# A change to a kernel

A Trainium2 kernel in raw Bass. Each change is traced through the code before it is run; then its result is given, and at the end why.

## The inputs

From the reference program:

~~~python
D_MODEL = 1024
BATCH = 1
SEQ = 256
DEPTH = 1
N_MOD = 6
EPS = 1e-6
GM_CHUNK = 128
GM_HEAD = 128
GM_GROUPS = D_MODEL // GM_HEAD
GM_WIDTH = GM_GROUPS * GM_HEAD
SSM_INNER = 2 * D_MODEL
SSM_HEAD_DIM = 64
SSM_HEADS = SSM_INNER // SSM_HEAD_DIM
SSM_GROUPS = 8
SSM_STATE = 128
SSM_CONV = 4
SSM_CHUNK = 128
CONV_DIM = SSM_INNER + 2 * SSM_GROUPS * SSM_STATE
D_FF = 4 * D_MODEL
IN_SIZES = (GM_WIDTH, GM_WIDTH, SSM_INNER, CONV_DIM, SSM_HEADS, D_MODEL, D_MODEL)
IN_WIDTH = sum(IN_SIZES)
MOBA_HEAD_DIM = 64
MOBA_HEADS = (D_MODEL // 2) // MOBA_HEAD_DIM
MOBA_WIDTH = MOBA_HEADS * MOBA_HEAD_DIM
MOBA_BLOCK = 256
MOBA_TOPK = 3
Q_BLOCK = 128
GLA_HEADS = 4
GLA_VAL_DIM = (D_MODEL // 2) // GLA_HEADS
GLA_KEY_DIM = GLA_VAL_DIM // 2
GLA_VWIDTH = GLA_HEADS * GLA_VAL_DIM
GLA_KWIDTH = GLA_HEADS * GLA_KEY_DIM
GLA_GATE_RANK = 16
GLA_GATE_TAU = 16.0
GLA_CHUNK = 64
MIX_WIDTH = MOBA_WIDTH + GLA_VWIDTH
D_FF_2 = 256 * ((8 * D_MODEL // 3 + 255) // 256)
CONV_WIDTH = 3
def setup_inputs(seed=0):
    out = dict(first_inputs(seed))
    for name, value in second_inputs(seed + 1).items():
        if name != "x":
            out[name + "_2"] = value
    return out
def setup_inputs(seed=0):
    import zlib
    import numpy as np
    out = dict(_drawn_inputs(seed))
    spreads = {}
    factors = {'gm_norm_w': 8.0,
     'gm_bs': 3.605,
     'conv_b': 8.0,
     'd_skip': 5.008,
     'ssm_norm_w': 4.883,
     'attn_norm_g_2': 3.033,
     'b_gate_2': 2.853,
     'gla_norm_g_2': 6.55,
     'ffn_norm_g_2': 3.97,
     'conv_b_2': 4.075,
     'final_norm_g_2': 2.848}
    for name, (base, spread) in spreads.items():
        noise = np.random.default_rng([zlib.crc32(name.encode()), seed]).standard_normal(out[name].shape)
        drawn = base * np.exp(spread * noise) if base else spread * noise
        out[name] = jnp.asarray(drawn.astype(out[name].dtype))
    for name, factor in factors.items():
        out[name] = (out[name] * factor).astype(out[name].dtype)
    return out
~~~

## The kernel

This version passes the check below. Parts that the changes do not touch are left out, as marked.

~~~python
from contextlib import ExitStack, contextmanager
import concourse.bass as bass
from concourse import mybir
ALU = mybir.AluOpType
ACT = mybir.ActivationFunctionType
AX_X = mybir.AxisListType.X
F32 = mybir.dt.float32
F32R = mybir.dt.float32r
U32 = mybir.dt.uint32
P = 128
T = 256
TT = T // P
D = 1024
KT = D // P
EPS = 1e-6
NT = 4
SLOTS = 4
GROUPS_SGU = 8
HEADS = 32
SSD_GROUPS = 8
HPG = HEADS // SSD_GROUPS
FF_TILES = 32
GLU_TILES = 22
# ... lines 24 to 30 left out
COL, NCOLS = {}, 0
for _name, _w in _WIDTHS:
    COL[_name] = NCOLS
    NCOLS += _w
STAGES = [("v", 2, 1), ("u", 2, 1), ("xbc", 8, 1), ("zg", 8, 1), ("gm", 2, 1), ("ssm", 2, 2), ("out", 2, 1),
          ("ff1", 8, 1), ("ff2", 2, 4), ("in2", 6, 1), ("out2", 2, 1), ("up", 11, 1), ("down", 2, 3)]
GROUP, _g = {}, 0
# ... lines 38 to 47 stand in the diff
UNITS = 6
# ... lines 49 to 58 stand in the diff
    def __call__(self, ins):
        self.n += 1
        ins.then_inc(self.sem, 1)
        self.eng.wait_ge(self.sem, self.base + self.n)
    @contextmanager
    def loop(self, trips, per):
        start = self.n
        with self.eng.Fori(0, trips) as i:
            self.base, self.n = i * per + start, 0
            yield i
            assert self.n == per, self.n
        self.base, self.n = 0, start + trips * per
# ... lines 71 to 75 left out
def two_blocks(nc, panels, x_t, cols_d, square_d, ws_t, bs_rows, wdt_d, wglr_d, wgu_d, rope_d, levels_d, neg_d, out):
    with ExitStack() as ctx:
        def at(name, kb, shape, dt=F32):
            return nc.alloc_sbuf_tensor_at(name, [P] + shape, dt, offset=16896 + int(kb * 1024))
        def sem(name):
            return ctx.enter_context(nc.semaphore(name))
# ... lines 82 to 88 stand in the diff
        xbc = at("xbc", 72, [32, T])
        zg = at("zg", 104, [32, T])
        u_sb = at("u_sb", 136, [KT, T])
        v_sb = at("v_sb", 144, [TT, D])
# ... lines 93 to 113 left out
        tmp_a = at("tmp_a", 160, [KT, T])
        tmp_b = at("tmp_b", 168, [KT, T])
# ... lines 116 to 144 left out
        cols = at("cols", 176, [NCOLS])
        square = at("square", 178.25, [4, P])
        ones = at("ones", 180.25, [P])
        avg_d = at("avg_d", 180.75, [P])
        avg_g = at("avg_g", 181.25, [P])
        avg_v = at("avg_v", 181.75, [P])
        modc = at("modc", 182.25, [48])
        silu_c = at("silu_c", 182.5, [8])
        eps = at("eps", 182.625, [1])
        zero8 = at("zero8", 182.6875, [8])
# ... lines 155 to 164 left out
        wglr_hi = at("wglr_hi", 192.5, [KT, 16], F32R)
        wglr_lo = at("wglr_lo", 193.5, [KT, 16], F32R)
# ... lines 167 to 175 stand in the diff
        exp_a = at("exp_a", 205, [HEADS])
        junk = at("junk", 205.25, [16])
        upto, after, ident, turn = (square[:, i, :] for i in range(4))
# ... lines 179 to 195 stand in the diff
            "convolution": "tap_act tap_dve conv_done xbc_done",
            "SSD": "stg_ok upto_ok xw_ok cin_ok t_mm cb_mm seg_mm cum_mm st_mm y_mm xdt_ok cbm_ok m_ok y_ok "
                   "btok_ok decay_ok ecum_ok state_ok",
            "gated group norm": "silu_z sig_ok g_ok g2_ok gsq_ok gs_mm gs_ok grt_ok gdiag_ok grow_mm yb_f yb_h yb0_ok yb_ok",
# ... lines 200 to 206 left out
            "a register's wait was carried (read by nobody)": "settled",
        }
        S = {n: sem(n) for line in names.values() for n in line.split()}
        def col(name, k=0, n=1):
            return cols[:, COL[name] + k:COL[name] + k + n]
        def col_at(name, k):
            return cols[:, bass.ds(k + COL[name], 1)]
        block = ctx.enter_context(nc.Block())
# ... lines 215 to 232 stand in the diff
                sp.dma_start(out[:, 2 * q:2 * q + 2, :], tmp_a[:, 2 * q:2 * q + 2, :]).then_inc(S["stored"], 16)
            sp.wait_ge(S["stored"], 4 * 16)
# ... lines 235 to 239 left out
        def flat(ap):
            return ap.rearrange("p a b -> p (a b)")
# ... lines 242 to 257 stand in the diff
            pool.wait_ge(S["sgu_in"], 32)
            nc.gpsimd.affine_select(out=wst[:], in_=wst[:], pattern=[[0, GROUPS_SGU], [1, P]], base=0,
                                    channel_multiplier=-1, compare_op=ALU.is_ge, fill=0.0).then_inc(S["ws_masked"], 1)
            def ssd_side(g, par, first=False):
                pool.wait_ge(S["y_ok"], g + 1)
# ... lines 263 to 265 left out
                nc.gpsimd.tensor_copy(stg[:, par, 3:4], xbc[:, bass.ds(g + 24, 1), :]).then_inc(S["stg_ok"], 1)
# ... lines 267 to 327 left out
        def _(act):
            def split_hi(g, s, rg=None):
                rg = landed_group(g) if rg is None else rg
                act.wait_ge(landed[s], rg * 16 + 16)
                need(act, used, g * SLOTS + (s + 1 - SLOTS))
                nc.scalar.copy(w_hi[:, s, :], raw[:, s, :]).then_inc(hi_done, 1)
            def split_all(g, rg=None):
                for s in range(SLOTS):
                    split_hi(g, s, rg)
            def evac(dst, g, par, func=ACT.Copy):
                act.wait_ge(used, g * SLOTS + SLOTS)
                if not isinstance(g, int):
                    settle(act)
                src = proj_ps[:, par].rearrange("p (n t) -> p n t", n=dst.shape[1])
                if func == ACT.Copy:
                    return nc.scalar.copy(dst, src).then_inc(evac_act, 1)
# ... lines 344 to 350 stand in the diff
                        nc.scalar.activation(tmp_a[:, k], xres[:, k], ACT.Square, scale=weight(k)).then_inc(S["sqw_done"], 1)
            def root(n, src=None):
                if src is None:
# ... lines 354 to 361 stand in the diff
            def ahead(g):
                return lambda k: split_hi(g, SLOTS - 1) if k == 3 else None
            act.wait_ge(S["cols_in"], 16)
# ... lines 365 to 386 stand in the diff
                                     accum_out=small[:, t:t + 1]).then_inc(S["v_ss"], 1)
            act.wait_ge(S["v_ss"], 2)
            nc.scalar.activation(small[:, 2:4], small[:, 0:2], ACT.Sqrt, bias=eps[:], scale=1.0 / D).then_inc(S["v_rt"], 1)
            for s in range(SLOTS):
                split_hi(GROUP["u"] + 1, s)
                if s == 0:
                    act.wait_ge(S["dt_abs"], 1)
                    nc.scalar.activation(dts[:, 5], dts[:, 4], ACT.Exp, scale=-1.0).then_inc(S["dt_exp"], 1)
# ... lines 395 to 407 left out
            def last_tap(c, acc, w, b, done):
                for nt in range(NT):
                    ins = nc.scalar.activation(acc[:, c % 2, nt], proj_ps[:, c % 2, nt * T:nt * T + T], ACT.Identity,
                                               bias=b(NT * c + nt), scale=w(NT * c + nt))
# ... lines 412 to 611 left out
            for c in range(12):
# ... lines 613 to 618 left out
                if c < 11:
                    act.wait_ge(used, (GROUP["up"] + c) * SLOTS + SLOTS)
# ... lines 621 to 628 left out
        def _(dve):
            step = Steps(dve, S["dve_step"])
            tt, ts, stt = nc.vector.tensor_tensor, nc.vector.tensor_scalar, nc.vector.scalar_tensor_tensor
            def split_lo(g, s):
                dve.wait_ge(hi_done, g * SLOTS + (s + 1))
                tt(out=w_lo[:, s, :], in0=raw[:, s, :], in1=w_hi[:, s, :].bitcast(F32), op=ALU.subtract).then_inc(taken, 1)
# ... lines 635 to 657 stand in the diff
                step(nc.vector.reciprocal(dst, stat[:, 0]))
# ... lines 659 to 670 stand in the diff
                        dve.wait_ge(S["nrm_t"], KT * a + k + 1)
                        stt(out=act_lo[:, k], in0=tmp_a[:, k], scalar=shift(k), in1=act_hi[:, k].bitcast(F32),
                            op0=ALU.add, op1=ALU.subtract).then_inc(S["nrm_lo"], 1)
                        beside(k)
# ... lines 675 to 681 left out
            def add_residual(j, par, gate=None):
                for nt in range(NT):
                    k = 4 * j + nt
                    src = proj_ps[:, par, nt * T:nt * T + T]
                    if gate is None:
                        last = tt(out=xres[:, k], in0=xres[:, k], in1=src, op=ALU.add)
                    else:
                        last = stt(out=xres[:, k], in0=src, scalar=modc[:, gate + k:gate + k + 1], in1=xres[:, k],
                                   op0=ALU.mult, op1=ALU.add)
                    last.then_inc(S["res_ok"], 1)
            nc.vector.memset(ones[:], 1.0).then_inc(S["ready"], 1)
            nc.vector.memset(avg_d[:], 1.0 / D).then_inc(S["ready"], 1)
            nc.vector.memset(avg_g[:], 1.0 / 256).then_inc(S["ready"], 1)
            nc.vector.memset(avg_v[:], 1.0 / P).then_inc(S["ready"], 1)
            nc.vector.memset(eps[:], EPS).then_inc(S["ready"], 1)
            nc.vector.memset(zero8[:], 0.0).then_inc(S["ready"], 1)
            for n, (name, credit) in enumerate((("seg_mm", 2), ("cum_mm", 1), ("ecum_ok", 1),
                                                ("state_ok", 1), ("y_ok", 2), ("gs_mm", 1), ("gs_ok", 1))):
# ... lines 700 to 728 stand in the diff
                    in1=spread(col("dt_bias", 0, HEADS), 1, TT), op=ALU.add))
            stt(out=dts[:, 4], in0=dts[:, 3], scalar=-1.0, in1=dts[:, 3], op0=ALU.mult, op1=ALU.max).then_inc(S["dt_abs"], 1)
            split_lo(u1, 0)
            dve.wait_ge(S["dt_exp"], 1)
            ts(out=dts[:, 6], in0=dts[:, 5], scalar1=1.0, scalar2=None, op0=ALU.add).then_inc(S["dt_u"], 1)
# ... lines 734 to 763 left out
            def earlier_taps(c, pair, acc, taps, w, first_tap, last_evac, tap_sem, done):
                tiles = (2 * pair, 2 * pair + 1)
                behind = (c * NT + 2 * pair) * (taps - 2)
                for n, back in enumerate(range(1, taps)):
                    for nt in tiles:
# ... lines 769 to 773 left out
                        else:
                            dve.wait_ge(tap_sem, behind + 2 * (n - 1) + nt % 2 + 1)
                        ins = stt(out=out, in0=proj_ps[:, c % 2, nt * T:nt * T + T - back], scalar=w(NT * c + nt, taps - 1 - back),
                                  in1=out, op0=ALU.mult, op1=ALU.add)
                        ins.then_inc(done if back == taps - 1 else tap_sem, 1)
# ... lines 779 to 781 left out
            for c in range(9):
                for s in range(SLOTS):
                    if c and s < 2:
                        conv_taps(c - 1, s)
                    split_lo(GROUP["xbc"] + c + 1, s)
                if c == 0:
                    dve.wait_ge(S["sgu_hi"], 1)
# ... lines 789 to 797 stand in the diff
                   in0=aux[:, 0].rearrange("p (c h d) -> p c h d", c=2, h=HPG),
                   in1=spread(dts[:, 0, :, bass.ds(g * HPG, HPG)], 3, 64), op=ALU.mult).then_inc(S["xdt_ok"], 1)
                dve.wait_ge(S["btok_ok"], g + 1)
                tt(out=cbm[:], in0=aux[:, 1, 0:2 * P].rearrange("p (c i) -> p c i", c=2), in1=spread(upto, 1, 2),
                   op=ALU.mult).then_inc(S["cbm_ok"], 1)
                mod_panel_of(1)
                for c in range(2):
                    mod_panel_of(2 + c)
                    dve.wait_ge(S["decay_ok"], g * 2 + (c + 1))
                    dve.wait_ge(S["cbm_ok"], g + 1)
                    tt(out=decay[:, c], in0=decay[:, c], in1=spread(cbm[:, c], 1, HPG), op=ALU.mult).then_inc(S["m_ok"], 1)
                for s in range(SLOTS):
                    split_lo(g + (GROUP["zg"] + 2), s)
                dve.wait_ge(S["y_mm"], g + 1)
                for pair in range(2):
                    last_y = stt(out=xbc[:, bass.ds(g * 2 + pair, 1), :].rearrange("p a t -> p (a t)"), in0=stg[:, par, pair],
# ... lines 814 to 831 stand in the diff
                tt(out=zg[:, 16 + 4 * j:20 + 4 * j], in0=zg[:, 16 + 4 * j:20 + 4 * j],
                   in1=proj_ps[:, j].rearrange("p (n t) -> p n t", n=NT), op=ALU.mult).then_inc(evac_dve, 1)
            dve.wait_ge(S["grt_ok"], 1)
            step(nc.vector.reciprocal(g_stat[:, 1], g_stat[:, 1]))
# ... lines 836 to 840 left out
            for q in range(4):
                dve.wait_ge(S["grow_mm"], q + 1)
                for k in range(4 * q, 4 * q + 4):
                    last = stt(out=xbc[:, k], in0=xbc[:, k], scalar=col("ssm_norm_w", k),
                               in1=aux[:, q, (k // 2 % 2) * T:(k // 2 % 2) * T + T], op0=ALU.mult, op1=ALU.mult)
                last.then_inc(S["yb_f"], 1)
# ... lines 847 to 902 left out
            tt(out=wglr_lo[:], in0=wglr[:], in1=wglr_hi[:].bitcast(F32), op=ALU.subtract).then_inc(S["narrow_ok"], 1)
            step(nc.vector.memset(scores_t[:], 0.0))
            i2 = GROUP["in2"]
            split_all(i2 + 1)
            dve.wait_ge(S["nrm_t"], 3 * KT)
            broadcast(3, stat[:, 2], wait=False)
            def first_output(ks):
                for k in ks:
                    last = stt(out=xres[:, k], in0=xres[:, k], scalar=col("final_norm_w", k), in1=rs_ps, op0=ALU.mult, op1=ALU.mult)
                step(last)
            dve.wait_ge(S["gate_mm"], 1)
            for t in range(2):
                last = ts(out=og[:, t], in0=aux[:, 1, t * T:t * T + T], scalar1=col("b_gate", t), scalar2=None, op0=ALU.add)
# ... lines 916 to 922 stand in the diff
            split_lo(i2 + 2, 1)
# ... lines 924 to 931 left out
            for t in range(2):
                last = nc.vector.tensor_tensor_scan(out=glog[:, t], data0=gt[:, 1, t], data1=gt[:, 0, t], initial=0.0,
# ... lines 934 to 1065 left out
            for k in range(KT):
                last = stt(out=tmp_a[:, k], in0=xres[:, k], scalar=col("final_g", k), in1=rs_ps, op0=ALU.mult, op1=ALU.mult)
# ... lines 1068 to 1070 left out
        def _(pe):
            mm = nc.tensor.matmul
            def panel(g, s, par, x_hi, x_lo, k0=0, first=False, last=False, rg=None, ks=2, release=1):
                rg = landed_group(g) if rg is None else rg
                pe.wait_ge(taken, rg * SLOTS + (s + 1))
                for nt in range(NT):
                    dst = proj_ps[:, par, nt * T:nt * T + T]
                    for k in range(ks):
                        hi = w_hi[:, s, k * 512 + nt * P:k * 512 + nt * P + P]
                        lo = w_lo[:, s, k * 512 + nt * P:k * 512 + nt * P + P]
                        xh, xl = x_hi[:, k0 + k], x_lo[:, k0 + k]
                        mm(dst, hi, xh, start=first and k == 0 and nt % 2 == 0, stop=False, skip_group_check=True)
                        mm(dst, hi, xl, start=False, stop=False, skip_group_check=True)
                        ins = mm(dst, lo, xh, start=False, stop=last and k == ks - 1, skip_group_check=True)
                ins.then_inc(used, release)
            def chunk(g, par, rg=None, x_ready=None):
                for s in range(SLOTS):
# ... lines 1088 to 1113 stand in the diff
                        for t in range(TT):
                            ins = mm(aux[:, 2, w * TT + t:w * TT + t + 1], sq[:, k, t * P:t * P + P], avg_d[:, 0:1],
                                     start=k + w + t == 0, stop=k == KT - 1, skip_group_check=True)
# ... lines 1117 to 1141 stand in the diff
                    xh, xl = (a[:, k, t * P:t * P + P] for a in (act_hi, act_lo))
                    dst = aux[:, 0, t * HEADS:t * HEADS + HEADS]
                    mm(dst, xh, wdt_hi[:, k], start=k == 0, stop=False)
# ... lines 1145 to 1147 left out
            pe.wait_ge(evac_act, 1)
            chunk(GROUP["u"], 0)
            pe.wait_ge(S["dt_ok"], 1)
            pe.wait_ge(S["early_in"], 32)
            mm(aux[:, 1, 0:HEADS], after, dts[:, 1, 0], start=True, stop=True).then_inc(S["wend_mm"], 1)
            pe.wait_ge(evac_act, 2)
# ... lines 1154 to 1166 left out
            with pe.Fori(0, 3) as i:
                for par in range(2):
                    c = i * 2 + (2 + par)
                    pe.wait_ge(S["conv_done"], c * NT - NT)
                    chunk(c + GROUP["xbc"], par, c + landed_group(GROUP["xbc"]))
            zg0 = landed_group(GROUP["zg"])
            pe.wait_ge(S["conv_done"], 7 * NT)
            chunk(GROUP["zg"], 0)
            pe.wait_ge(S["sgu_y"], 1)
            def group_sum(g):
                last = isinstance(g, int) and g == SSD_GROUPS - 1
# ... lines 1178 to 1181 left out
                pe.wait_ge(S["gs_ok"], g + 1)
                for k in range(1 + last):
                    for t in range(TT):
# ... lines 1185 to 1191 stand in the diff
                x, b, c_t = stg[:, par, 0:2], stg[:, par, 2], stg[:, par, 3]
                pe.wait_ge(evac_act, g + EVAC_ZG)
                if last:
# ... lines 1195 to 1197 left out
                pe.wait_ge(S["ecum_ok"], g + 1)
# ... lines 1199 to 1207 left out
                for c in range(2):
                    pe.wait_ge(S["upto_ok"], g * 2 + (c + 1))
# ... lines 1210 to 1216 stand in the diff
                pe.wait_ge(S["xdt_ok"], g + 1)
                mm(aux[:, 0], ones_r[:], flat(a_upto_hi[:, 1]), start=True, stop=False)
                mm(aux[:, 0], ones_r[:], flat(a_upto_lo[:, 1]), start=False, stop=True).then_inc(S["cum_mm"], 1)
# ... lines 1220 to 1225 left out
                mm(aux[:, 1, 0:T], b_tok[:], xw[:], start=True, stop=True).then_inc(S["st_mm"], 1)
# ... lines 1227 to 1233 left out
                pe.wait_ge(S["cin_ok"], g + 1)
                for h in range(HPG):
# ... lines 1236 to 1250 stand in the diff
                if s == 0:
# ... lines 1252 to 1258 stand in the diff
                for g in range(2):
# ... lines 1260 to 1309 left out
            def level_mm(l):
# ... lines 1311 to 1317 left out
                for t in range(1 if l == 8 else TT):
                    for h in range(GLA_HEADS):
                        rows, pair = slice(64 * (h % 2), 64 * (h % 2) + 64), h // 2
# ... lines 1321 to 1329 left out
            for c in range(2):
                pe.wait_ge(evac_act, EVAC_IN2 + 1 + c)
                for s in range(SLOTS):
                    panel(i2 + 2 + c, s, c, act_hi, act_lo, 2 * s, s == 0, s == 3)
# ... lines 1334 to 1340 stand in the diff
                    pe.wait_ge(S["lev_ok"], 8 + s)
                    for nt in range(NT):
                        ins = mm(aux[:, 2 - 2 * s + nt // 2, (nt % 2) * T:(nt % 2) * T + T], turn, (q_sb, k_sb)[s][:, nt],
# ... lines 1344 to 1379 left out
            def out2_panel(n):
                j, k0 = OUT2_PANELS[n]
                panel(o2 + n // SLOTS, n % SLOTS, j, mix_hi, mix_lo, k0, k0 == 0, k0 == 6)
# ... lines 1383 to 1389 stand in the diff
                        pe.wait_ge(evac_act, EVAC_IN2 + 6)
# ... lines 1391 to 1398 left out
                if w == 0:
                    pe.wait_ge(evac_act, EVAC_IN2 + 5)
                    pe.wait_ge(S["lev_ok"], 9)
                    for h in range(GLA_HEADS):
                        dst = proj_ps[:, 0, h * T:h * T + T]
# ... lines 1404 to 1448 left out
def kernel(**inputs):
# ... lines 1450 to 1452 left out
    w = {k: np.asarray(v) for k, v in inputs.items()}
# ... lines 1454 to 1463 stand in the diff
    in2 = np.concatenate([w2[:, 1536:2048], w2[:, 0:512], w2[:, 512:1024], w2[:, 2560:3072], w2[:, 2048:2560],
                          w2[:, 1024:1536]], 1)
    out2 = np.concatenate([w["w_out_2"][0][512:], w["w_out_2"][0][:512]], 0)
    half = GLU_TILES * P
    def glu_order(a):
        lead = a.shape[:-1]
# ... lines 1470 to 1476 stand in the diff
    def tiles(v):
        return np.ascontiguousarray(v.reshape(-1, P).T)
# ... lines 1479 to 1481 left out
        "b_mod": tiles(w["b_mod"][0]), "conv_w": taps(w["conv_w"][0]), "conv_b": tiles(w["conv_b"][0]),
# ... lines 1483 to 1508 left out
        "panels": stream, "x_t": by_row_tile(w["x"][0].T), "cols": table, "square": square,
# ... lines 1510 to 1520 left out
~~~

## The check

Each version is built for the chip and then run in the instruction-level simulator with its race detector on. The run must end, and the outputs must be finite and agree with the reference within bounds. A version can fail by a data race, a semaphore race, a deadlock, NaN or inf, wrong values, a read of memory that it has not written, or a refusal by the build. The simulator fills memory that was never written with NaN and refuses most reads of bytes that still belong to an earlier tile.

## Change 1, to the kernel above

~~~diff
--- before.py
+++ after.py
@@ -38,10 +38,9 @@
 for _name, _c, _n in STAGES:
     GROUP[_name] = _g
     _g += _c * _n
-MOD_FIRST = 4
-MOD_SPARE = 3
-RAW_FIRST = MOD_FIRST - MOD_SPARE
-N_RAW = _g + 12 - MOD_SPARE
+MOD_PAIRS_FIRST = 2
+N_MOD_FIRST = MOD_PAIRS_FIRST * KT
+N_RAW = _g + 8
 EVAC_XBC, EVAC_ZG, EVAC_FF1, EVAC_IN2, EVAC_UP = 4, 12, 20, 28, 34
 RES_OUT, RES_FF2, RES_OUT2, RES_DOWN = 0, 8, 16, 24
 N_READY = 6
@@ -49,10 +48,10 @@
 OUT2_PANELS = [(0, 0), (0, 2), (1, 0), (1, 2), (0, 4), (0, 6), (1, 4), (1, 6)]
 def landed_group(g):
     if g <= GROUP["zg"]:
-        return RAW_FIRST + g
+        return g
     if g <= GROUP["gm"]:
-        return RAW_FIRST + GROUP["zg"] + 2 * (g - GROUP["zg"]) - 1
-    return RAW_FIRST + 8 + g
+        return GROUP["zg"] + 2 * (g - GROUP["zg"]) - 1
+    return 8 + g
 class Steps:
     def __init__(self, eng, sem):
         self.eng, self.sem, self.base, self.n = eng, sem, 0, 0
@@ -82,7 +81,7 @@
         raw = at("raw", 0, [SLOTS, 1024])
         w_hi = at("w_hi", 16, [SLOTS, 1024], F32R)
         w_lo = at("w_lo", 32, [SLOTS, 1024], F32R)
-        spare = [at(f"spare_{n}", kb, [SLOTS, 1024]) for n, kb in enumerate((16, 32, 104))]
+        mod_first = at("mod_first", 72, [N_MOD_FIRST, 1024])
         xres = at("xres", 48, [KT, T])
         act_hi = at("act_hi", 56, [KT, T], F32R)
         act_lo = at("act_lo", 64, [KT, T], F32R)
@@ -167,9 +166,7 @@
         dts = at("dts", 194.5, [8, TT, HEADS])
         a_hi = at("a_hi", 195.25, [TT, HEADS], F32R)
         a_lo = at("a_lo", 195.5, [TT, HEADS], F32R)
-        mod_acc = at("mod_acc", 196.5, [2, 512])
-        mod_scaled = at("mod_scaled", 72, [KT, 512])
-        mod_pool = at("mod_pool", 88, [512])
+        mod_acc = at("mod_acc", 196.5, [1024])
         diag = at("diag", 202.5, [TT, P])
         stat = at("stat", 204.875, [4, TT])
         small = at("small", 204.5, [96])
@@ -179,17 +176,18 @@
         proj_ps = ctx.enter_context(nc.psum_tensor("proj_ps", [P, 2, NT * T], F32))
         aux = ctx.enter_context(nc.psum_tensor("aux", [P, 4, 512], F32))
         landed = [sem(f"landed_{s}") for s in range(SLOTS)]
-        spare_in = [sem(f"spare_in_{n}") for n in range(MOD_SPARE * SLOTS)]
+        mod_in = [sem(f"mod_in_{n}") for n in range(KT + KT // 2)]
+        x_in = [sem(f"x_in_{n}") for n in range(2)]
         hi_done = sem("hi_done")
         taken = sem("taken")
         used = sem("used")
         evac_act = sem("evac_act")
         evac_dve = sem("evac_dve")
         names = {
-            "SP or GpSimd or ACT loads": "cols_in x_in early_in sgu_in late_in",
+            "SP or GpSimd or ACT loads": "cols_in early_in sgu_in late_in",
             "an engine's own steps": "dve_step pool_step",
             "memsets and first conversions": "ready c_ready narrow_hi_ok narrow_ok ws_masked exp_a_ok",
-            "modulation": "spare_used scaled_ok pool_sum mod_mm mod_done",
+            "modulation": "mod_acc_ok mod_mm mod_done",
             "RMS norms": "sq_done ms_mm rt_done rs_done nrm_t nrm_hi nrm_lo sqw_done sq_sum sqw_sum rs_mm ratio_ok res_ok",
             "SGU": "v_ss v_rt v_ready sgu_mm sgu_y sgu_hi sgu_done",
             "dt": "dt_mm dt_abs dt_exp dt_u dt_ln dt_ok a_hi_ok a_parts_ok sums_ok wend_mm wend_ok",
@@ -215,18 +213,19 @@
         @block.sync
         def _(sp):
             sp.dma_start(cols[:], cols_d).then_inc(S["cols_in"], 16)
+            for j in range(2):
+                sp.dma_start(xres[:, 4 * j:4 * j + 4, :], x_t[:, 4 * j:4 * j + 4, :]).then_inc(x_in[j], 16)
+            for k in range(KT):
+                sp.dma_start(mod_first[:, k, :], panels[k]).then_inc(mod_in[k], 16)
             for s in range(SLOTS):
-                sp.dma_start(raw[:, s, :], panels[s]).then_inc(landed[s], 16)
-            sp.dma_start(xres[:], x_t).then_inc(S["x_in"], 16)
-            for s in range(SLOTS):
-                for m in range(2):
-                    sp.dma_start(spare[m][:, s, :], panels[(m + 1) * SLOTS + s]).then_inc(spare_in[m * SLOTS + s], 16)
-            for s in range(SLOTS):
-                sp.dma_start(spare[2][:, s, :], panels[3 * SLOTS + s]).then_inc(spare_in[2 * SLOTS + s], 16)
+                sp.dma_start(raw[:, s, :], panels[N_MOD_FIRST + s]).then_inc(landed[s], 16)
+            for n in range(KT // 2):
+                two = slice(KT + 2 * n, KT + 2 * n + 2)
+                sp.dma_start(mod_first[:, two, :], panels[two].rearrange("a p n -> p a n")).then_inc(mod_in[KT + n], 16)
             with sp.Fori(1, N_RAW) as i:
                 for s in range(SLOTS):
                     sp.wait_ge(taken, i * SLOTS + (s + 1 - SLOTS))
-                    sp.dma_start(raw[:, s, :], panels[bass.ds(i * SLOTS + (MOD_SPARE * SLOTS + s), 1)].rearrange("a p n -> p (a n)")
+                    sp.dma_start(raw[:, s, :], panels[bass.ds(i * SLOTS + (N_MOD_FIRST + s), 1)].rearrange("a p n -> p (a n)")
                                  ).then_inc(landed[s], 16)
             for q in range(4):
                 sp.wait_ge(S["fin_ok"], q + 1)
@@ -242,16 +241,10 @@
         @block.gpsimd
         def _(pool):
             step = Steps(pool, S["pool_step"])
+            pool.wait_ge(landed[3], 16)
             for dst, src in ((square, square_d), (wdt, wdt_d)):
                 pool.dma_start(dst[:], src).then_inc(S["early_in"], 16)
-            for k in range(1, KT):
-                pool.wait_ge(S["scaled_ok"], k + 1)
-                ins = nc.gpsimd.tensor_tensor(out=mod_pool[:], in0=mod_scaled[:, 0] if k == 1 else mod_pool[:], in1=mod_scaled[:, k],
-                                              op=ALU.add)
-                if k < KT - 1:
-                    step(ins)
-            ins.then_inc(S["pool_sum"], 1)
-            pool.wait_ge(landed[3], (RAW_FIRST + 1) * 16)
+            pool.wait_ge(landed[3], 2 * 16)
             for dst, src in ((wst, ws_t), (bs_sb, bs_rows)):
                 pool.dma_start(dst[:], src).then_inc(S["sgu_in"], 16)
             pool.wait_ge(S["early_in"], 32)
@@ -344,7 +337,9 @@
                 return nc.scalar.activation(dst, src, func).then_inc(evac_act, 1)
             def squares(j, res=None, weight=None):
                 for k in range(4 * j, 4 * j + 4):
-                    if res is not None:
+                    if res is None:
+                        act.wait_ge(x_in[j], 16)
+                    else:
                         act.wait_ge(S["res_ok"], res + k + 1)
                     nc.scalar.activation(tmp_b[:, k], xres[:, k], ACT.Square).then_inc(S["sq_done"], 1)
                     if weight:
@@ -354,8 +349,8 @@
                     act.wait_ge(S["ms_mm"], n + 1)
                 nc.scalar.activation(stat[:, 0], aux[:, 2, 0:TT] if src is None else src, ACT.Sqrt, bias=eps[:]
                                      ).then_inc(S["rt_done"], 1)
-            def norm_hi(a, shift, beside):
-                for k in range(KT):
+            def norm_hi(a, shift, beside, ks=range(KT)):
+                for k in ks:
                     act.wait_ge(S["nrm_t"], KT * a + k + 1)
                     nc.scalar.activation(act_hi[:, k], tmp_a[:, k], ACT.Identity, bias=shift(k)).then_inc(S["nrm_hi"], 1)
                     beside(k)
@@ -365,22 +360,28 @@
             act.wait_ge(S["ready"], N_READY)
             nc.scalar.activation(silu_c[:], col("c", 0, 8), ACT.Silu).then_inc(S["c_ready"], 1)
             nc.scalar.activation(exp_a[:], col("a_log", 0, HEADS), ACT.Exp).then_inc(S["exp_a_ok"], 1)
-            act.wait_ge(S["x_in"], 16)
             for j in range(2):
                 squares(j)
-            act.wait_ge(S["c_ready"], 1)
-            for k in range(KT):
-                act.wait_ge(spare_in[k // 2], 16)
-                nc.scalar.activation(mod_scaled[:, k], spare[0][:, k // 2, 512 * (k % 2):512 * (k % 2) + 512], ACT.Identity,
-                                     bias=zero8[:, 0:1], scale=silu_c[:, k:k + 1]).then_inc(S["scaled_ok"], 1)
-            act.wait_ge(S["ready"], N_READY)
-            root(0)
+            act.wait_ge(S["ms_mm"], 1)
+            nc.scalar.activation(flat(diag[:]), aux[:, 2, 0:T], ACT.Sqrt, bias=eps[:]).then_inc(S["rt_done"], 1)
+            split_hi(0, 0)
+            split_hi(0, 1)
+            norm_hi(0, lambda k: modc[:, k:k + 1], lambda k: None, range(4))
+            split_hi(0, 2)
+            split_hi(0, 3)
             act.wait_ge(S["early_in"], 32)
             nc.scalar.copy(wdt_hi[:], wdt[:]).then_inc(S["narrow_hi_ok"], 1)
-            norm_hi(0, lambda k: modc[:, k:k + 1], lambda k: split_hi(0, k // 2) if k % 2 else None)
+            split_hi(1, 0)
+            split_hi(1, 1)
+            norm_hi(0, lambda k: modc[:, k:k + 1], lambda k: None, range(4, KT))
+            split_hi(1, 2)
+            split_hi(1, 3)
             for j in range(2):
-                split_all(GROUP["v"] + j + 1)
-                evac(v_sb[:, :, 512 * j:512 * j + 512], GROUP["v"] + j, j, ACT.Gelu_apprx_tanh)
+                for s in range(2 * j, 2 * j + 2):
+                    split_hi(GROUP["u"], s)
+                act.wait_ge(used, SLOTS + 2 * j + 2)
+                nc.scalar.activation(v_sb[:, :, 512 * j:512 * j + 512], proj_ps[:, j].rearrange("p (n t) -> p n t", n=TT),
+                                     ACT.Gelu_apprx_tanh).then_inc(evac_act, 1)
             act.wait_ge(evac_act, 2)
             for t in range(TT):
                 nc.scalar.activation(flat(tmp_b[:, 4 * t:4 * t + 4]), v_sb[:, t], ACT.Square,
@@ -635,23 +636,29 @@
             def split_all(g):
                 for s in range(SLOTS):
                     split_lo(g, s)
-            def mod_panel(src, par, s, done, count):
-                acc = mod_acc[:, par]
-                for k in range(2):
-                    half, c_k = src[:, 512 * k:512 * k + 512], silu_c[:, 2 * s + k:2 * s + k + 1]
-                    if s == 0 and k == 0:
-                        step(ts(out=acc, in0=half, scalar1=c_k, scalar2=0.0, op0=ALU.mult, op1=ALU.add))
-                    elif k == 0:
-                        step(stt(out=acc, in0=half, scalar=c_k, in1=acc, op0=ALU.mult, op1=ALU.add))
-                    else:
-                        stt(out=acc, in0=half, scalar=c_k, in1=acc, op0=ALU.mult, op1=ALU.add).then_inc(done, 1)
-                        dve.wait_ge(done, count)
-            def mod_raw_panel(rg, par, s):
+            def mod_panel(src, k, done, count):
+                c_k = silu_c[:, k:k + 1]
+                if k == 0:
+                    ts(out=mod_acc[:], in0=src, scalar1=c_k, scalar2=0.0, op0=ALU.mult, op1=ALU.add).then_inc(done, 1)
+                else:
+                    stt(out=mod_acc[:], in0=src, scalar=c_k, in1=mod_acc[:], op0=ALU.mult, op1=ALU.add).then_inc(done, 1)
+                dve.wait_ge(done, count)
+            def mod_first_panel(n):
+                if n < KT or n % 2 == 0:
+                    dve.wait_ge(mod_in[n if n < KT else KT + (n - KT) // 2], 16)
+                mod_panel(mod_first[:, n], n % KT, S["mod_acc_ok"], n + 1)
+            def mod_raw_panel(rg, s, k):
                 dve.wait_ge(landed[s], rg * 16 + 16)
-                mod_panel(raw[:, s], par, s, taken, rg * SLOTS + (s + 1))
-            def mod_evac(m):
-                dve.wait_ge(S["mod_mm"], m + 1)
-                tt(out=modc[:, bass.ds(m * 4, 4)], in0=aux[:, 3, 0:4], in1=cols[:, bass.ds(m * 4 + COL["b_mod"], 4)],
+                mod_panel(raw[:, s], k, taken, rg * SLOTS + (s + 1))
+            def mod_first_evac(half):
+                dve.wait_ge(S["mod_mm"], half + 1)
+                part = lambda ap: ap.rearrange("p (a n) -> p a n", a=2)[:, :, 4 * half:4 * half + 4]
+                tt(out=part(modc[:, 0:16]), in0=part(aux[:, 1, 0:16]), in1=part(col("b_mod", 0, 16)),
+                   op=ALU.add).then_inc(S["mod_done"], 1)
+                dve.wait_ge(S["mod_done"], half + 1)
+            def mod_evac(pair):
+                dve.wait_ge(S["mod_mm"], pair + (MOD_PAIRS_FIRST + 1))
+                tt(out=modc[:, bass.ds(pair * 8 + 16, 8)], in0=aux[:, 3, 0:8], in1=cols[:, bass.ds(pair * 8 + (COL["b_mod"] + 16), 8)],
                    op=ALU.add).then_inc(S["mod_done"], 1)
             def inverse(n, dst):
                 dve.wait_ge(S["rt_done"], n + 1)
@@ -659,12 +666,12 @@
             def broadcast(n, src, wait=True):
                 tt(out=diag[:], in0=spread(ident, 1, TT), in1=spread(src, 2, P), op=ALU.mult).then_inc(S["rs_done"], 1)
                 if wait:
-                    dve.wait_ge(S["rs_mm"], n + 1)
+                    dve.wait_ge(S["rs_mm"], n)
             rs_ps = aux[:, 3, 0:T]
-            def norm_apply(a, scale, shift, beside):
-                for pair in range(0, KT, 2):
+            def norm_apply(a, scale, shift, beside, ks=range(KT), rs=rs_ps):
+                for pair in ks[::2]:
                     for k in (pair, pair + 1):
-                        stt(out=tmp_a[:, k], in0=xres[:, k], scalar=scale(k), in1=rs_ps, op0=ALU.mult,
+                        stt(out=tmp_a[:, k], in0=xres[:, k], scalar=scale(k), in1=rs, op0=ALU.mult,
                             op1=ALU.mult).then_inc(S["nrm_t"], 1)
                     for k in (pair, pair + 1):
                         dve.wait_ge(S["nrm_hi"], KT * a + k + 1)
@@ -700,29 +707,37 @@
                 nc.vector.memset(junk[:, n:n + 1], 0.0).then_inc(S[name], credit)
             dve.wait_ge(S["cols_in"], 16)
             dve.wait_ge(S["c_ready"], 1)
-            for s in range(SLOTS):
-                mod_raw_panel(0, 0, s)
-            for s in range(SLOTS):
-                dve.wait_ge(spare_in[SLOTS + s], 16)
-                mod_panel(spare[1][:, s], 1, s, S["spare_used"], s + 1)
-            inverse(0, stat[:, 1])
-            dve.wait_ge(S["early_in"], 32)
-            broadcast(0, stat[:, 1], wait=False)
+            for k in (8, 32):
+                step(ts(out=col("b_mod", k, 8), in0=col("b_mod", k, 8), scalar1=1.0, scalar2=None, op0=ALU.add))
+            for n in range(KT):
+                mod_first_panel(n)
+            dve.wait_ge(S["rt_done"], 1)
+            step(nc.vector.reciprocal(flat(diag[:]), flat(diag[:])))
+            dve.wait_ge(x_in[0], 16)
+            split_lo(0, 0)
+            def first_norm(half):
+                norm_apply(0, lambda k: modc[:, 8 + k:9 + k], lambda k: modc[:, k:k + 1], lambda k: None,
+                           range(4 * half, 4 * half + 4), flat(diag[:]))
+            mod_first_evac(0)
+            first_norm(0)
+            split_lo(0, 1)
             dve.wait_ge(S["mod_mm"], 1)
-            for s in range(SLOTS):
-                dve.wait_ge(spare_in[2 * SLOTS + s], 16)
-                mod_panel(spare[2][:, s], 0, s, S["spare_used"], SLOTS + s + 1)
-            dve.wait_ge(S["mod_mm"], MOD_FIRST)
-            dve.wait_ge(S["rs_mm"], 1)
-            tt(out=modc[:, 0:16], in0=aux[:, 1, 0:16], in1=col("b_mod", 0, 16), op=ALU.add).then_inc(S["mod_done"], MOD_FIRST)
-            dve.wait_ge(S["mod_done"], MOD_FIRST)
-            step(ts(out=modc[:, 8:16], in0=modc[:, 8:16], scalar1=1.0, scalar2=None, op0=ALU.add))
-            norm_apply(0, lambda k: modc[:, 8 + k:9 + k], lambda k: modc[:, k:k + 1],
-                       lambda k: split_lo(0, k // 2) if k % 2 else None)
+            mod_first_panel(KT)
+            split_lo(0, 2)
+            mod_first_panel(KT + 1)
+            mod_first_panel(KT + 2)
+            split_lo(0, 3)
+            for n in range(KT + 3, 2 * KT):
+                mod_first_panel(n)
+            split_lo(1, 0)
+            dve.wait_ge(x_in[1], 16)
+            mod_first_evac(1)
+            first_norm(1)
+            for s in range(1, SLOTS):
+                split_lo(1, s)
             dve.wait_ge(S["narrow_hi_ok"], 1)
             tt(out=wdt_lo[:], in0=wdt[:], in1=wdt_hi[:].bitcast(F32), op=ALU.subtract).then_inc(S["narrow_ok"], 1)
-            for g in range(1, GROUP["u"] + 1):
-                split_all(g)
+            split_all(GROUP["u"])
             u1 = GROUP["u"] + 1
             dve.wait_ge(S["dt_mm"], 1)
             step(tt(out=dts[:, 3], in0=aux[:, 0, 0:TT * HEADS].rearrange("p (t h) -> p t h", t=TT),
@@ -789,9 +804,10 @@
                     dve.wait_ge(S["sgu_y"], 2)
                     tt(out=ya_lo[:], in0=u_sb[:], in1=ya_hi[:].bitcast(F32), op=ALU.subtract).then_inc(S["sgu_done"], 1)
             zg0 = landed_group(GROUP["zg"])
-            def ssd_dve(g, par):
-                mod_panel_of = lambda s: mod_raw_panel(g * 2 + (zg0 + 2), par, s)
-                dve.wait_ge(S["mod_mm"], g + (MOD_FIRST - 1))
+            def ssd_dve(g, par, mod):
+                mod_panel_of = lambda s: mod_raw_panel(g * 2 + (zg0 + 2), s, SLOTS * par + s)
+                if par == 0:
+                    dve.wait_ge(S["mod_mm"], mod + MOD_PAIRS_FIRST)
                 mod_panel_of(0)
                 dve.wait_ge(S["t_mm"], g + 1)
                 tt(out=xdt[:].rearrange("p c (h d) -> p c h d", h=HPG),
@@ -814,18 +830,18 @@
                                  scalar=col_at("d_skip", g * 2 + pair), in1=aux[:, 2, pair * T:pair * T + T],
                                  op0=ALU.mult, op1=ALU.add)
                 last_y.then_inc(S["y_ok"], 1)
-                mod_evac(g + MOD_FIRST)
+                if par == 1:
+                    mod_evac(mod)
                 dve.wait_ge(S["silu_z"], g + 1)
                 dve.wait_ge(S["y_ok"], g + 3)
                 y = xbc[:, bass.ds(g * 2, 2), :]
                 tt(out=y, in0=y, in1=zg[:, bass.ds(g * 2, 2), :], op=ALU.mult).then_inc(S["g_ok"], 1)
-            ssd_dve(0, 0)
-            with step.loop(3, 2 * SLOTS) as i:
-                ssd_dve(i * 2 + 1, 1)
-                ssd_dve(i * 2 + 2, 0)
-            ssd_dve(7, 1)
-            dve.wait_ge(S["mod_done"], 12)
-            step(ts(out=modc[:, 32:40], in0=modc[:, 32:40], scalar1=1.0, scalar2=None, op0=ALU.add))
+            ssd_dve(0, 0, 0)
+            with dve.Fori(0, 3) as i:
+                ssd_dve(i * 2 + 1, 1, i)
+                ssd_dve(i * 2 + 2, 0, i + 1)
+            ssd_dve(7, 1, 3)
+            dve.wait_ge(S["mod_done"], 6)
             def branch_gm(j):
                 dve.wait_ge(S["sig_ok"], 1)
                 dve.wait_ge(used, (GROUP["gm"] + j + 1) * SLOTS)
@@ -916,7 +932,7 @@
             step(last)
             stt(out=gt[:, 0], in0=og[:, 0:2], scalar=-1.0, in1=og[:, 0:2], op0=ALU.mult, op1=ALU.max).then_inc(S["gx_abs"], 1)
             split_lo(i2 + 2, 0)
-            dve.wait_ge(S["rs_mm"], 4)
+            dve.wait_ge(S["rs_mm"], 3)
             first_output(range(4))
             dve.wait_ge(S["gx_exp"], 1)
             ts(out=gt[:, 2], in0=gt[:, 1], scalar1=1.0, scalar2=None, op0=ALU.add).then_inc(S["gx_u"], 1)
@@ -1088,26 +1104,21 @@
                     if x_ready:
                         pe.wait_ge(x_ready[0], x_ready[1] + 2 * s + 2)
                     panel(g, s, par, act_hi, act_lo, 2 * s, s == 0, s == SLOTS - 1, rg)
-            def token_panel(g, s, par):
+            def token_panel(g, s, par, k0, first=False, last=False):
                 pe.wait_ge(taken, landed_group(g) * SLOTS + (s + 1))
                 for t in range(TT):
                     dst = proj_ps[:, par, t * 512:t * 512 + 512]
                     for k in range(2):
                         wh, wl = w_hi[:, s, k * 512:k * 512 + 512], w_lo[:, s, k * 512:k * 512 + 512]
-                        xh, xl = (a[:, 2 * s + k, t * P:t * P + P] for a in (act_hi, act_lo))
-                        mm(dst, xh, wh, start=s == 0 and k == 0, stop=False)
+                        xh, xl = (a[:, k0 + k, t * P:t * P + P] for a in (act_hi, act_lo))
+                        mm(dst, xh, wh, start=first and k == 0, stop=False)
                         mm(dst, xh, wl, start=False, stop=False)
-                        ins = mm(dst, xl, wh, start=False, stop=s == SLOTS - 1 and k == 1)
+                        ins = mm(dst, xl, wh, start=False, stop=last and k == 1)
                 ins.then_inc(used, 1)
-            def chunk_tokens(g, par, x_ready=None):
-                for s in range(SLOTS):
-                    if x_ready:
-                        pe.wait_ge(x_ready[0], x_ready[1] + 2 * s + 2)
-                    token_panel(g, s, par)
             def mean_square(n, ks, weighted=False):
                 for k in ks:
                     for w, (sq, done, summed) in enumerate(((tmp_b, "sq_done", "sq_sum"), (tmp_a, "sqw_done", "sqw_sum"))[:1 + weighted]):
-                        if n > 0 and k == 0:
+                        if k == 0:
                             pe.wait_ge(S[summed], 1 if w else n)
                         else:
                             pe.wait_ge(S[done], (0 if w else KT * n) + k + 1)
@@ -1117,25 +1128,30 @@
                 if KT - 1 in ks:
                     ins.then_inc(S["ms_mm"], 1)
             def row_of(n):
-                pe.wait_ge(S["rs_done"], n + 1)
+                pe.wait_ge(S["rs_done"], n)
                 mm(aux[:, 3, 0:T], ones[:], flat(diag[:]), start=True, stop=True).then_inc(S["rs_mm"], 1)
-            def mod_sum(dst, acc):
-                for nt in range(NT):
-                    ins = mm(dst[:, nt:nt + 1], acc[:, nt * P:nt * P + P], ones[:, 0:1], start=True, stop=True)
+            def mod_sum(cols_ps):
+                for nt, dst in enumerate(cols_ps):
+                    ins = mm(dst, mod_acc[:, nt * P:nt * P + P], ones[:, 0:1], start=True, stop=True)
                 ins.then_inc(S["mod_mm"], 1)
+            def mod_first_sum(half):
+                pe.wait_ge(S["mod_acc_ok"], (half + 1) * KT)
+                mod_sum([aux[:, 1, n:n + 1] for a in (0, 8) for n in range(a + 4 * half, a + 4 * half + 4)])
             pe.wait_ge(S["ready"], N_READY)
-            pe.wait_ge(taken, SLOTS)
-            mod_sum(aux[:, 1, 0:4], mod_acc[:, 0])
-            mean_square(0, range(KT))
-            pe.wait_ge(S["pool_sum"], 1)
-            mod_sum(aux[:, 1, 4:8], mod_pool[:])
-            pe.wait_ge(S["spare_used"], SLOTS)
-            mod_sum(aux[:, 1, 8:12], mod_acc[:, 1])
-            row_of(0)
-            pe.wait_ge(S["spare_used"], 2 * SLOTS)
-            mod_sum(aux[:, 1, 12:16], mod_acc[:, 0])
-            for j in range(2):
-                chunk_tokens(GROUP["v"] + j, j, (S["nrm_lo"], 0))
+            for k in range(KT):
+                pe.wait_ge(S["sq_done"], k + 1)
+                ins = mm(aux[:, 2, 0:T], avg_d[:], tmp_b[:, k], start=k == 0, stop=k == KT - 1)
+            ins.then_inc(S["ms_mm"], 1)
+            mod_first_sum(0)
+            for half in range(2):
+                for j in range(2):
+                    for s in range(2):
+                        k0 = 4 * half + 2 * s
+                        if j == 0:
+                            pe.wait_ge(S["nrm_lo"], k0 + 2)
+                        token_panel(GROUP["v"] + half, 2 * j + s, j, k0, k0 == 0, k0 == 6)
+                if half == 0:
+                    mod_first_sum(1)
             pe.wait_ge(S["narrow_ok"], 1)
             for t in range(TT):
                 for k in range(KT):
@@ -1185,7 +1201,7 @@
                         ins = mm(aux[:, 1, 3 * P + t:3 * P + t + 1], g_sq[:, k, t * P:t * P + P], avg_g[:, 0:1],
                                  start=k + t == 0, stop=k == last, skip_group_check=True)
                 ins.then_inc(S["gs_mm"], 1)
-            def ssd(g, par, first=False, last=False):
+            def ssd(g, par, mod, first=False, last=False):
                 x_hi, x_lo = (ya_hi, ya_lo) if last else (act_hi, act_lo)
                 zg_panel = lambda s: panel(g + (GROUP["zg"] + 1), s, 1 - par, x_hi, x_lo, 2 * s, s == 0, s == SLOTS - 1,
                                            g * 2 + (zg0 + 1))
@@ -1210,7 +1226,7 @@
                     if c == 0:
                         pe.wait_ge(S["y_ok"], g + 2)
                     else:
-                        pe.wait_ge(S["mod_done"], g + MOD_FIRST)
+                        pe.wait_ge(S["mod_done"], mod + MOD_PAIRS_FIRST)
                     mm(aux[:, 2 + c], after_r[:], flat(a_upto_hi[:, c]), start=True, stop=False)
                     mm(aux[:, 2 + c], after_r[:], flat(a_upto_lo[:, c]), start=False, stop=True).then_inc(S["seg_mm"], 1)
                 zg_panel(1)
@@ -1236,15 +1252,16 @@
                     mm(y(h, 1), xdt[:, 1, 64 * h:64 * h + 64], decay[:, 1, h], start=True, stop=False)
                     ins = mm(y(h, 1), state[:, 64 * h:64 * h + 64], c_in[:, h], start=False, stop=True)
                 ins.then_inc(S["y_mm"], 1)
-                pe.wait_ge(taken, g * (2 * SLOTS) + (zg0 + 3) * SLOTS)
-                mod_sum(aux[:, 3, 0:4], mod_acc[:, par])
+                if par == 1:
+                    pe.wait_ge(taken, g * (2 * SLOTS) + (zg0 + 3) * SLOTS)
+                    mod_sum([aux[:, 3, n:n + 1] for n in range(8)])
             pe.wait_ge(S["sums_ok"], 1)
             pe.wait_ge(S["conv_done"], 8 * NT)
-            ssd(0, 0, first=True)
+            ssd(0, 0, 0, first=True)
             with pe.Fori(0, 3) as i:
-                ssd(i * 2 + 1, 1)
-                ssd(i * 2 + 2, 0)
-            ssd(7, 1, last=True)
+                ssd(i * 2 + 1, 1, i)
+                ssd(i * 2 + 2, 0, i + 1)
+            ssd(7, 1, 3, last=True)
             pe.wait_ge(evac_act, EVAC_ZG + 8)
             for s in range(SLOTS):
                 panel(GROUP["gm"] + 1, s, 1, ya_hi, ya_lo, 2 * s, s == 0, s == SLOTS - 1)
@@ -1252,7 +1269,7 @@
                     group_sum(7)
                 for q in ((), (), (0, 1), (2, 3))[s]:
                     pe.wait_ge(S["gdiag_ok"], q + 1)
-                    pe.wait_ge(*((S["ecum_ok"], 9), (S["gs_ok"], 9), (S["y_ok"], 10), (S["mod_done"], 12))[q])
+                    pe.wait_ge(*((S["ecum_ok"], 9), (S["gs_ok"], 9), (S["y_ok"], 10), (S["mod_done"], 6))[q])
                     mm(aux[:, q], ones[:], flat(g_diag[:, q]), start=True, stop=True).then_inc(S["grow_mm"], 1)
             for j in range(2):
                 pe.wait_ge(evac_dve, j + 1)
@@ -1334,7 +1351,7 @@
                     level_mm(4 * c + s)
             pe.wait_ge(evac_act, EVAC_IN2 + 3)
             for s in range(SLOTS):
-                token_panel(i2 + 4, s, 0)
+                token_panel(i2 + 4, s, 0, 2 * s, s == 0, s == SLOTS - 1)
                 if s == 0:
                     level_mm(8)
                 if s < 2:
@@ -1383,7 +1400,7 @@
             pe.wait_ge(evac_act, EVAC_IN2 + 4)
             for w in range(2 * SLOTS):
                 if w < SLOTS:
-                    token_panel(i2 + 5, w, 1)
+                    token_panel(i2 + 5, w, 1, 2 * w, w == 0, w == SLOTS - 1)
                 else:
                     if w == SLOTS:
                         pe.wait_ge(S["gla_ok"], 1)
@@ -1454,10 +1471,12 @@
     def panels_of(m):
         rows, n = m.shape
         return m.reshape(rows // 256, 2, P, n // 512, 512).transpose(3, 0, 2, 1, 4).reshape(-1, P, 1024)
-    w_in, w_mod = w["w_in"][0], panels_of(w["w_mod"][0])
+    w_in = w["w_in"][0]
+    w_mod = w["w_mod"][0].reshape(KT, P, 12, 512)[:, :, [0, 2, 1, 3] + list(range(4, 12))]
+    w_mod = w_mod.reshape(KT, P, 6, 1024).transpose(2, 0, 1, 3).reshape(-1, P, 1024)
     u0, v0, z0, x0, dt0, g0 = 0, 1024, 2048, 4096, 8192, 8224
     z_gates = panels_of(np.concatenate([w_in[:, z0:x0], w_in[:, g0:g0 + 2048]], 1)).reshape(8, 4, P, 1024)
-    gm_in, mod_in = panels_of(w["w_branch_gm"][0]), w_mod[16:].reshape(8, 4, P, 1024)
+    gm_in, mod_in = panels_of(w["w_branch_gm"][0]), w_mod[N_MOD_FIRST:].reshape(8, 4, P, 1024)
     beside_mod = np.concatenate([z_gates[1:], gm_in[None, :4]], 0)
     alternate = np.stack([beside_mod, mod_in], 1).reshape(-1, P, 1024)
     w2 = w["w_in_2"][0]
@@ -1470,7 +1489,7 @@
         return np.moveaxis(a.reshape(lead + (2, GLU_TILES // 2, 2 * P)), -3, -2).reshape(lead + (2 * half,))
     down = np.concatenate([w["w_ffn_down_2"][0], np.zeros((256, D), np.float32)], 0)
     stream = np.concatenate([
-        w_mod[:16], panels_of(w_in[:, v0:z0]), panels_of(w_in[:, u0:v0]), panels_of(w_in[:, x0:dt0]), z_gates[0], alternate,
+        w_mod[:N_MOD_FIRST], panels_of(w_in[:, v0:z0])[[0, 1, 4, 5, 2, 3, 6, 7]], panels_of(w_in[:, u0:v0]), panels_of(w_in[:, x0:dt0]), z_gates[0], alternate,
         gm_in[4:], panels_of(w["w_branch_ssm"][0]), panels_of(w["w_out"][0]),
         panels_of(w["w_ff1"][0]), panels_of(w["w_ff2"][0]), panels_of(in2), panels_of(out2)[[4 * j + k // 2 for j, k in OUT2_PANELS]],
         panels_of(glu_order(w["w_ffn_up_2"][0])), panels_of(down)], 0)
~~~

### Trace

1. The diff in order.
- Constants: `MOD_PAIRS_FIRST = 2`, `N_MOD_FIRST = 16`, `N_RAW = _g + 8`; `landed_group` loses its offset.
- SBUF: `mod_first` at 72 KB, [16, 1024]; `mod_acc` becomes [1024]; spare, scaled and pool buffers go.
- Semaphores: `mod_in` (12), `x_in` (2) and `mod_acc_ok` arrive; `spare_in` and four names go.
- SP: x in halves, eight single mod panels, raw group 0, four paired mod panels, then the stream.
- GpSimd: the modulation sum goes.
- ACT: first sqrt into `diag`; splits and `norm_hi` by halves; new v evacuation.
- DVE: 1024-wide modulation, 1 added into `b_mod`, halved first norm, SSD modulation by pairs, `rs_mm` down one.
- PE: broadcast mean square, `mod_first_sum`, half-ordered v panels, `mod_sum` only for par 1, `mod_done` counts halved.
- Host: `w_mod` and v panels reordered.

2. Layout. `mod_first` takes 16 × 4096 B = 64 KiB, from 72 to 136, ending where `u_sb` starts. It overlays `xbc` and `zg`. Their first evacuations come after DVE's `first_norm(1)`, behind all 16 mod panels. `mod_acc` is 4096 B, as its old [2, 512] shape was. Buffers on left-out lines in that range cannot be judged.

3. Does the host order match? Chunks of 512 are `[0, 2, 1, 3, 4..11]`. Pair 0 holds chunks 0 and 2, modc columns 0–3 and 8–11; pair 1 holds 4–7 and 12–15. `mod_first_sum(half)` writes `for a in (0, 8) for n in range(a + 4 * half, a + 4 * half + 4)`: half 0 gives 0–3, 8–11. The transpose gives panel index pair*8+k, agreeing with `n % KT` as the silu column. `part(...)` picks the same columns.

4. v panels. `[0,1,4,5,2,3,6,7]` puts j0r0, j0r1, j1r0, j1r1 in group 0 and r2, r3 in group 1. PE uses slot `2 * j + s` and `k0 = 4 * half + 2 * s`: slot 2 of group 1 is j1r2 with k0 = 4, right. Start is set only at k0 = 0, k = 0, once in each t's own bank, and nothing else clears the proj banks before half 1; `mod_first_sum(1)` writes aux bank 1.

5. Raw groups. v 0, 1; u 2, 3; xbc 4–11; zg 12; zg+1 lands at 13; the first mod group is 0*2+12+2 = 14. The last mod group is 28, gm at 27, gm+1 at 8+21 = 29. `alternate` has 8 pairs, groups 13–28. The total is `_g + 8`. SP's index i*4+16+s starts at 20 for i = 1, directly after group 0.

6. First norm values. `mm(aux[:, 2, 0:T], avg_d[:], tmp_b[:, k]...)` puts the mean square in every partition, [128, 256]. ACT waits `ms_mm` 1 and writes 256 elements of `diag`; DVE waits `rt_done` 1 and inverts it under `step`. `norm_apply` takes it as `rs`. The `eps` and `avg_d` memsets are behind `ready`. DVE waits `x_in[0]` and `x_in[1]` before the corresponding xres reads.

7. Is the 1 added once? `for k in (8, 32): step(ts(... scalar1=1.0 ...))` runs after `cols_in`, and both old additions to modc are deleted. `step` completes each before later DVE reads. ACT reads other columns of `cols`. Correct.

8. Could startup deadlock? ACT splits (0,0), (0,1), then waits `nrm_t` 1. DVE does panels 0–7, the reciprocal, `split_lo(0,0)`, evac(0) with `mod_mm` 1 (PE needs `mod_acc_ok` 8), then norm k = 0–3; ACT answers with `nrm_hi`. DVE's `split_lo(0,1..3)` need hi_done 2, 3, 4, supplied without a wait on later DVE work.
PE runs four panels (taken 1–4, nrm_lo 2 and 4), then waits `mod_acc_ok` 16. DVE reaches that without these four panels; all it needs from PE is `ms_mm` 1 (through ACT) and `mod_mm` 1, which PE issues before them. `split_lo(1,0)` needs hi_done 5, thus used ≥ 1 and `early_in` 32; GpSimd loads follow `landed[3]` 16, which SP issued unconditionally. Then evac(1) has `mod_mm` 2, and norm 4–7 needs ACT past `split_hi(1,1)`, used ≥ 2. No cycle.

9. Is weight overwriting safe? `split_hi(1,s)` needs used s+1, the token panel that read that slot; `split_lo(1,s)` is behind its hi_done. SP's refill at i = 1 waits taken s+1. For group 2, s needs used 5+s. v evacuation j waits `SLOTS + 2 * j + 2`: 6, then 8. Used 5, 6 are j0's half-1 panels and 7, 8 are j1's. Both proj halves are complete when read, and PE's u chunk waits `evac_act` 1.

10. `mod_acc` hazards. PE reads after `mod_acc_ok` 8; DVE's panel 8 follows `mod_mm` 1. The second read is after 16; the SSD rewrite waits `mod + 2` = 2 for mod 0. Each panel waits for its own completion before the next, which matters because the Trainium skill says DRAIN does not make a same-engine read-after-write safe. Bank 1: evac(0) is completed by its `mod_done` wait before panel 8, so PE's second sum cannot collide with that read.

11. SSD loop. g = 0: columns 0–3 into taken 57–60. g = 1: columns 4–7, taken to (16+1)*4 = 68; PE waits 1*8+15*4 = 68, then eight columns and `mod_mm` 3. `mod_evac(0)` waits 3 and makes `mod_done` 3. g = 2 has mod 1: DVE waits `mod_mm` 3, PE's bank 3 write waits `mod_done` 3. Middle, i = 1: g = 3 has mod 1 and writes modc 24–31; g = 4 waits 4. Last, g = 7: evac(3) writes 40–47, waits `mod_mm` 6, giving `mod_done` 6, which both later waits name.

12. With the par 0 sum removed, is bank 3 still ordered between g = 0 and g = 1? ACT's decay output must reach `decay_ok`, DVE multiplies and signals `m_ok`, and the y matmuls read that decay. The exact PE wait is on left-out lines; that dependence predates this change.

13. Does replacing `step.loop` spoil the step counts? Its assertion demanded eight steps per trip, exactly one per mod panel for two groups. The new `mod_panel` uses no step, so `dve.Fori` leaves the count constant.

14. Shifted counts. No broadcast 0 exists, so `rs_done` and `rs_mm` both run one lower; `broadcast`, `row_of` and the 4→3 wait agree. `ms_mm`, `rt_done` and `nrm_t` keep their values. DVE's removed `early_in` wait is covered by `narrow_hi_ok`, which ACT issues after `early_in` 32, before DVE reads wdt and later ident.

15. Legality: the new matmuls write fp32 PSUM within one bank; DVE takes one PSUM input in the evacuations; paired DMAs have 128 partitions outermost. `mod_in[KT + n]` covers two panels and DVE waits it on even n, before either is read.

16. No fault was followed to a failure. The riskiest access is the reused single `mod_acc` across PE and DVE, closed by `dve.wait_ge(S["mod_mm"], mod + MOD_PAIRS_FIRST)` and the PE `taken` wait. Remaining doubt is in left-out overlays and waits. The forecast is a pass.

Verdict before the run: it passes the check (chance of passing: 85 in 100).

### Result

The version passed the check.

## Why change 1 passed

A near version failed with a semaphore race:

~~~text
SemaphoreRace: DVE (I-1982) waits for semaphore $104 mod_in_0 >= 16, which can be met by SP (I-149) (incremented it to 16) and also by SP (I-161) (incremented it to 32): on hardware the wait may pass after either.
~~~

From that version to this one (the hunks that bear on the fault; 4 others are left out):

~~~diff
--- before.py
+++ after.py
@@ -177,5 +177,5 @@
         aux = ctx.enter_context(nc.psum_tensor("aux", [P, 4, 512], F32))
         landed = [sem(f"landed_{s}") for s in range(SLOTS)]
-        mod_in = [sem(f"mod_in_{k}") for k in range(KT)]
+        mod_in = [sem(f"mod_in_{n}") for n in range(KT + KT // 2)]
         x_in = [sem(f"x_in_{n}") for n in range(2)]
         hi_done = sem("hi_done")
@@ -220,6 +220,7 @@
             for s in range(SLOTS):
                 sp.dma_start(raw[:, s, :], panels[N_MOD_FIRST + s]).then_inc(landed[s], 16)
-            for k in range(KT, 2 * KT):
-                sp.dma_start(mod_first[:, k, :], panels[k]).then_inc(mod_in[k - KT], 16)
+            for n in range(KT // 2):
+                two = slice(KT + 2 * n, KT + 2 * n + 2)
+                sp.dma_start(mod_first[:, two, :], panels[two].rearrange("a p n -> p a n")).then_inc(mod_in[KT + n], 16)
             with sp.Fori(1, N_RAW) as i:
                 for s in range(SLOTS):
@@ -644,5 +645,6 @@
                 dve.wait_ge(done, count)
             def mod_first_panel(n):
-                dve.wait_ge(mod_in[n % KT], 16 * (n // KT + 1))
+                if n < KT or n % 2 == 0:
+                    dve.wait_ge(mod_in[n if n < KT else KT + (n - KT) // 2], 16)
                 mod_panel(mod_first[:, n], n % KT, S["mod_acc_ok"], n + 1)
             def mod_raw_panel(rg, s, k):
~~~

The easiest place to break was the arrival of sixteen modulation panels with no wait on SP between their loads. The near version sent panels 8 to 15 on the semaphores of panels 0 to 7, with `.then_inc(mod_in[k - KT], 16)`. DVE's wait for panel 0 was `mod_in` 0 >= 16. The message names that wait and two SP increments, to 16 and to 32. Nothing made SP hold the second load until DVE had passed the first wait or until the first load had completed.

The passing version gives `mod_in` `KT + KT // 2` = 12 semaphores: eight for the single panels and four for the paired loads, `.then_inc(mod_in[KT + n], 16)`. Each is incremented by one DMA and waited at 16. DVE waits at n = 8, 10, 12 and 14, and each wait covers panels n and n + 1.

The message faults a wait that can also be met by an increment it did not count, here one ordered neither after the wait nor after the increments that the wait counted. The Trainium skill's DMA page adds that two DMAs in flight on one semaphore can fill each other's count, and asks for one semaphore per in-flight slot. The `landed` semaphores are reused lawfully: SP first waits on `taken`, which follows use of the earlier load. Harm from the near version on a chip was not run.

The trace in hindsight. The deciding point is in step 15, but only in part: it matched `mod_in[KT + n]` to its two panels and to DVE's even n. It never asked whether any load semaphore gets a second increment before its wait, the risk that the near run exposed. Steps 8 to 11 recount correctly: refill at `taken` s + 1, v evacuations at 6 and 8, `taken` 68, final `mod_done` 6. Step 16 called `mod_acc` the riskiest access, which is a guess that no run ranks. Steps 2 and 12 left overlays and the PE wait behind `m_ok` on left-out lines; the pass settles these for the simulator, not for a chip.

To carry over. When a change issues many DMA loads up front, count the increments on each load semaphore and, where a wait does not count them all, require either one load per semaphore or an issuer's wait, ordered after the consumer's wait or after the earlier load's full increment, before reuse.
